# A change to a kernel

A Trainium2 kernel in Tile. Each change is traced through the code before it is run; then its result is given, and at the end why.

## The inputs

From the reference program:

~~~python
D_MODEL = 2048
BATCH = 1
SEQ = 512
DEPTH = 1
N_MIXERS = 2
GRID_W = 64
N_HEADS = 16
HEAD_DIM = D_MODEL // N_HEADS
WIN_H_MAX = 8
WIN_W = 16
CONV_WIDTH = 31
D_FF = 4 * D_MODEL
N_CONV_LAYERS = (DEPTH + N_MIXERS - 1) // N_MIXERS
N_NA_LAYERS = DEPTH // N_MIXERS
NORM_EPS = 1e-5
kernel_name = "hybrid_conformer_natten_encoder"
_drawn_inputs = setup_inputs
def setup_inputs(seed: int = 0) -> dict:
    key = jax.random.key(seed)
    ks = jax.random.split(key, 24)
    def nrm(k, shape, scale):
        return jax.random.normal(k, shape, jnp.float32) * scale
    d = D_MODEL
    return {
        "x": nrm(ks[0], (BATCH, SEQ, d), 1.0),
        "norm_mix_g": 1.0 + nrm(ks[1], (DEPTH, d), 0.02),
        "norm_ffn_g": 1.0 + nrm(ks[2], (DEPTH, d), 0.02),
        "final_norm_g": 1.0 + nrm(ks[3], (d,), 0.02),
        "conv_w_pw1": nrm(ks[4], (N_CONV_LAYERS, d, 2 * d), d ** -0.5),
        "conv_b_pw1": nrm(ks[5], (N_CONV_LAYERS, 2 * d), 0.02),
        "conv_w_dw": nrm(ks[6], (N_CONV_LAYERS, CONV_WIDTH, d), CONV_WIDTH ** -0.5),
        "conv_b_dw": nrm(ks[7], (N_CONV_LAYERS, d), 0.02),
        "conv_ln_g": 1.0 + nrm(ks[8], (N_CONV_LAYERS, d), 0.02),
        "conv_ln_b": nrm(ks[9], (N_CONV_LAYERS, d), 0.02),
        "conv_w_pw2": nrm(ks[10], (N_CONV_LAYERS, d, d), d ** -0.5),
        "conv_b_pw2": nrm(ks[11], (N_CONV_LAYERS, d), 0.02),
        "na_w_qkv": nrm(ks[12], (N_NA_LAYERS, d, 3 * d), d ** -0.5),
        "na_b_qkv": nrm(ks[13], (N_NA_LAYERS, 3 * d), 0.02),
        "na_rpb": nrm(ks[14], (N_NA_LAYERS, N_HEADS, 2 * WIN_H_MAX - 1, 2 * WIN_W - 1), 0.1),
        "na_w_o": nrm(ks[15], (N_NA_LAYERS, d, d), d ** -0.5),
        "na_b_o": nrm(ks[16], (N_NA_LAYERS, d), 0.02),
        "ffn_w_up": nrm(ks[17], (DEPTH, d, D_FF), d ** -0.5),
        "ffn_w_down": nrm(ks[18], (DEPTH, D_FF, d), D_FF ** -0.5),
    }
def setup_inputs(seed=0):
    import zlib
    import numpy as np
    out = dict(_drawn_inputs(seed))
    spreads = {}
    factors = {'norm_mix_g': 4.394,
     'norm_ffn_g': 3.32,
     'final_norm_g': 8.683,
     'conv_b_pw1': 4.394,
     'conv_ln_g': 4.199,
     'conv_ln_b': 4.88,
     'conv_b_pw2': 3.203,
     'conv_b_dw': 7.13}
    for name, (base, spread) in spreads.items():
        noise = np.random.default_rng([zlib.crc32(name.encode()), seed]).standard_normal(out[name].shape)
        drawn = base * np.exp(spread * noise) if base else spread * noise
        out[name] = __import__('jax').numpy.asarray(drawn.astype(out[name].dtype))
    for name, factor in factors.items():
        out[name] = (out[name] * factor).astype(out[name].dtype)
    return out
~~~

## The kernel

This version passes the check below. Lines that stand in the diff are not repeated here, as marked.

~~~python
from contextlib import ExitStack
import concourse.bass as bass
import concourse.tile as tile
from concourse import mybir
from concourse.masks import make_identity
from concourse._compat import with_exitstack
F32 = mybir.dt.float32
F32R = mybir.dt.float32r
AF = mybir.ActivationFunctionType
ALU = mybir.AluOpType
PSUM = bass.MemoryType.PSUM
P = 128
T = 512
D = 2048
DFF = 8192
NK = D // P
CW = 31
HALF = CW // 2
UW = T + CW - 1
EPS = 1e-5
C_GMIX, C_GFFN, C_GFIN, C_BA, C_BG, C_BDW, C_LNG, C_LNB, C_BPW2 = (16 * i for i in range(9))
# ... lines 22 to 37 stand in the diff
def conformer_layer(ctx: ExitStack, tc: tile.TileContext, xT, vecs, wdw, w1, w2, wup, wdn, outT):
    nc = tc.nc
    const = ctx.enter_context(tc.tile_pool(name="const", bufs=1))
    acts = ctx.enter_context(tc.tile_pool(name="acts", bufs=1))
    wpool = ctx.enter_context(tc.tile_pool(name="wpool", bufs=4))
    pp = ctx.enter_context(tc.tile_pool(name="pp", bufs=1, space=PSUM))
    ctx.enter_context(tc.manual_schedule(engines={mybir.EngineType.PE}))
    vec = const.tile([P, 144], F32, name="vec")
    wd = const.tile([P, NK, CW], F32, name="wd")
    ones = const.tile([P, P], F32, name="ones")
    nc.vector.memset(ones, 1.0)
    ident = const.tile([P, P], F32, name="ident")
# ... lines 50 to 55 stand in the diff
    nc.vector.memset(mhalf, -0.5)
    def col(base, k):
        return vec[:, base + k : base + k + 1]
    pieces = []
    w1v = w1.rearrange("(k p) (s c) -> p s k c", p=P, s=2)
    for j in range(NK):
        for k in range(0, NK, 4):
            pieces.append((w1v[:, :, k : k + 4, j * P : (j + 1) * P], [P, 2, 4, P]))
    n_p1 = len(pieces)
    def wide(w, r0, c0):
        pieces.append((w[r0 : r0 + 2 * P, c0 : c0 + 512].rearrange("(k p) c -> p k c", p=P), [P, 2, 512]))
    for g in range(4):
        for k in range(0, NK, 2):
            wide(w2, k * P, g * 512)
    for c in range(DFF // FF_CHUNK):
        for g in range(FF_CHUNK // 512):
            for k in range(0, NK, 2):
                wide(wup, k * P, c * FF_CHUNK + g * 512)
        for g in range(4):
            for k in range(0, FF_CHUNK // P, 2):
                wide(wdn, c * FF_CHUNK + k * P, g * 512)
    raws, prepped = {}, {}
    state = {"raw": 0, "prep": 0}
    def fetch(upto):
        while state["raw"] < min(upto, len(pieces)):
            i = state["raw"]
            src, shape = pieces[i]
            r = wpool.tile(shape, F32, tag="wr", name=f"wr{i}")
            if len(shape) == 4:
                for s in range(2):
                    nc.sync.dma_start(out=r[:, s], in_=src[:, s])
            else:
# ... lines 88 to 109 stand in the diff
        nc.tensor.matmul(out, lhsT=wl, rhs=xh, start=False, stop=stop, **kw)
# ... lines 111 to 148 stand in the diff
    for _ in range(WARM):
        nc.tensor.matmul(warm[:, 0:P], lhsT=ones, rhs=ones, start=True, stop=True)
    xg = [ph1.tile([P, 4, T], F32, tag=f"v{g}", name=f"x{g}", bufs=1) for g in range(4)]
    def load_x(k, n):
        nc.sync.dma_start(
            out=xg[k // 4][:, k % 4 : k % 4 + n, :],
            in_=xT[k * P : (k + n) * P].rearrange("(k p) t -> p k t", p=P),
        )
    nc.scalar.dma_start(out=vec, in_=vecs)
    load_x(0, 1)
    fetch(1)
    load_x(1, 1)
    load_x(2, 2)
    load_x(4, 2)
    fetch(2)
    load_x(6, 2)
    load_x(8, 4)
    fetch(3)
    load_x(12, 4)
    fetch(4)
    nc.sync.dma_start(out=wd, in_=wdw)
    ubuf = [ph1.tile([P, UW], F32, tag=f"u{i}", name=f"u{i}", bufs=1) for i in range(3)]
    for u in ubuf:
        nc.gpsimd.memset(u[:, 0:HALF], 0.0)
        nc.gpsimd.memset(u[:, HALF + T : UW], 0.0)
    def x_of(k):
        return xg[k // 4][:, k % 4, :]
    def split_scaled(pool, tag, name, src, g):
        hi = pool.tile([P, T], F32R, tag=tag[0], name=f"{name}h", bufs=1)
        lo = pool.tile([P, T], F32R, tag=tag[1], name=f"{name}l", bufs=1)
        nc.scalar.activation(out=hi, in_=src, func=AF.Copy, scale=g)
        nc.vector.scalar_tensor_tensor(
            out=lo, in0=src, scalar=g, in1=hi.bitcast(F32), op0=ALU.mult, op1=ALU.subtract
        )
        return hi, lo
    ah, al = [None] * NK, [None] * NK
    ssp = bank("x", "ssx")
    ss = ph1.tile([P, T], F32, tag="S", name="ss", bufs=1)
    for k in range(NK):
        if k % 4 == 2 or k == 0:
            prep(min((k + 2) // 4 + 1, 4))
        ah[k], al[k] = split_scaled(acts, (f"a{2 * k}", f"a{2 * k + 1}"), f"hx{k}", x_of(k), col(C_GMIX, k))
    for k in range(NK):
        sq = ph1.tile([P, T], F32, tag=("sq", "vt", "pc")[k % 3], name=f"sqx{k}")
        eng = SQ_ENG[k]
        if eng == "A":
            nc.scalar.activation(out=sq, in_=x_of(k), func=AF.Square)
        else:
            (nc.gpsimd if eng == "P" else nc.vector).tensor_mul(out=sq, in0=x_of(k), in1=x_of(k))
        if k == 0:
            nc.vector.tensor_copy(out=ssp, in_=sq)
        else:
            nc.vector.tensor_add(out=ss if k == NK - 1 else ssp, in0=sq, in1=ssp)
    def pw1(j, t0=0, n=T, more=False, hooks=None):
        pa, pg = bank("mm", f"pa{j}_{t0}")[:, 0:n], bank("mm", f"pg{j}_{t0}")[:, 0:n]
        for k in range(0, NK, 4):
            i = 4 * j + k // 4
            prep(min(i + 4, n_p1))
            wh, wl = prepped[i] if more else prepped.pop(i)
            for kk in range(4):
                if hooks and k + kk in hooks:
                    hooks[k + kk]()
                xh, xl = ah[k + kk][:, t0 : t0 + n], al[k + kk][:, t0 : t0 + n]
                for s, b in ((0, pa), (1, pg)):
                    mm3(b, wh[:, s, kk], wl[:, s, kk], xh, xl, k + kk == 0, k + kk == NK - 1)
        return pa, pg
    vg = [None] * 4
    box = {}
    def glu(j, pa, pg, t0=0):
        n = pa.shape[1]
        tg = ph1.tile([P, T], F32, tag="tg", name=f"tg{j}_{t0}", bufs=1)[:, 0:n]
        if j < PRE:
            nc.vector.tensor_mul(out=tg, in0=pg, in1=box["rmix"])
            pg = tg
# ... lines 223 to 228 stand in the diff
            pa = ta
        nc.vector.scalar_tensor_tensor(
            out=ubuf[j % 3][:, HALF + t0 : HALF + t0 + n],
            in0=pa,
            scalar=col(C_BA, j),
            in1=tg,
# ... lines 235 to 270 stand in the diff
                scalar=wd[:, j, c : c + 1],
                in1=src,
# ... lines 273 to 289 stand in the diff
            c = CW - 1 - i
            nc.tensor.matmul(
                acce[:, t0 : t0 + n],
                lhsT=box["dgw"][:, i],
                rhs=u[:, t0 + c : t0 + c + n],
                start=i == 0 and t0 == 0,
                stop=i == npe - 1,
                skip_group_check=True,
            )
    def shift():
        box["kb"] = bank("y", "kb")
        nc.tensor.matmul(box["kb"], lhsT=nmean, rhs=vg[0][:, 0, :], start=True, stop=True)
    def sums(j):
        v = vg[j // 4][:, j % 4, :]
        if j < SHIFT_FROM:
            nc.vector.tensor_add(out=v, in0=v, in1=box["kb"])
        sq = ph1.tile([P, T], F32, tag="sq", name=f"sq{j}")
        nc.scalar.activation(out=sq, in_=v, func=AF.Square)
        box[j] = (v, sq)
        if j == NK - 2:
            return
        if j == 0:
            box["S"] = ph1.tile([P, T], F32, tag="S", name="S", bufs=1)
            box["Q"] = ph1.tile([P, T], F32, tag="Q", name="Q", bufs=1)
            nc.gpsimd.tensor_copy(out=box["S"], in_=v)
            nc.gpsimd.tensor_copy(out=box["Q"], in_=sq)
        else:
            nc.gpsimd.tensor_add(out=box["S"], in0=box["S"], in1=v)
# ... lines 318 to 327 stand in the diff
        banks = pw1(j, hooks={X_AT[1]: x_sum, X_AT[2]: x_scale} if j == X_AT[0] else None)
        if j < PRE - 1:
            held = banks
            continue
        if j == PRE - 1:
            xn = ph1.tile([P, 3, T], F32, tag="xn", name="xn", bufs=1)
            for k in range(NK):
                t = xn[:, k % 3, :]
                if k % 2:
                    nc.gpsimd.tensor_mul(out=t, in0=x_of(k), in1=box["rmix"])
                else:
                    nc.vector.tensor_mul(out=t, in0=x_of(k), in1=box["rbank"])
                ah[k], al[k] = split_scaled(acts, (f"a{2 * k}", f"a{2 * k + 1}"), f"hn{k}", t, col(C_GMIX, k))
            if PRE == 2:
                glu(0, *held)
        glu(j, *banks)
        if j == 3:
            shift()
            for i in range(2):
                sums(i)
        if j >= 1:
            conv(j - 1, POOL_TAPS[j - 1])
            if j >= 3:
                sums(j - 1)
        if j == NK - 3:
            box["dgw"] = ph1.tile([P, PE_TAPS, P], F32, tag="xn", name="dgw", bufs=1)
            for i in range(PE_TAPS):
# ... lines 355 to 450 stand in the diff
    def group(nk, rows_hi, rows_lo, hooks=None, split=0):
        n = ng["n"]
        ng["n"] += 1
        banks = box["banks"] = [bank("mm" if n % 2 == 0 else "xxxy"[m], f"g{n}_{m}") for m in range(4)]
        i0 = pi["i"]
        pi["i"] += nk // 2
# ... lines 457 to 463 stand in the diff
            tok = slice(t0, t0 + w)
            order = [(kk, m) for kk in range(2) for m in range(4)]
            if w < T:
                order = [(kk, m) for m in range(4) for kk in range(2)]
            for kk, m in order:
                k = 2 * p + kk
                c = slice(m * P, (m + 1) * P)
                mm3(
                    banks[m][:, tok],
                    wh[:, kk, c],
                    wl[:, kk, c],
                    rows_hi[k][:, tok],
                    rows_lo[k][:, tok],
                    k == 0 and t0 == 0,
                    k == nk - 1,
                    skip_group_check=split > 0,
                )
        return banks
    hT = []
    gh, gl = [], []
    Q2 = None
# ... lines 485 to 491 stand in the diff
            for i in range(4):
                t = ph2.tile([P, 4, T], F32, tag=f"h{i}", name=f"h{i}", bufs=1)
                nc.sync.dma_start(out=t, in_=xT[i * 4 * P : (i + 1) * 4 * P].rearrange("(k p) t -> p k t", p=P))
                hT.append(t)
            Q2 = ph2.tile([P, T], F32, tag="Q2", name="Q2", bufs=1)
        for m in range(4):
            k = 4 * g + m
            h = hT[g][:, m, :]
            nc.vector.scalar_tensor_tensor(
                out=h, in0=banks[m], scalar=col(C_BPW2, k), in1=h, op0=ALU.add, op1=ALU.add
            )
            if g < 3:
                hi, lo = split_scaled(ph2, (f"b{2 * k}", f"b{2 * k + 1}"), f"g{k}", h, col(C_GFFN, k))
            else:
                hi, lo = split_scaled(acts, (f"a{16 + 2 * m}", f"a{17 + 2 * m}"), f"g{k}", h, col(C_GFFN, k))
            gh.append(hi)
            gl.append(lo)
            sq = ph2.tile([P, T], F32, tag="sq", name=f"sqh{k}")
            nc.scalar.activation(out=sq, in_=h, func=AF.Square)
            if k == 0:
                nc.gpsimd.tensor_copy(out=Q2, in_=sq)
            else:
# ... lines 514 to 522 stand in the diff
    Q3 = ph2.tile([P, T], F32, tag="Q2", name="Q3", bufs=1)
    for c in range(n_chunks):
        zh, zl = [], []
        for g in range(kc // 4):
            banks = group(NK, gh, gl, ffn_hooks if c == 0 and g == 0 else None)
            for m in range(4):
                k = 4 * g + m
                t = acts.tile([P, T], F32, tag=f"a{24 + k % 3}", name=f"zt{c}_{k}")
                nc.vector.scalar_tensor_tensor(
                    out=t, in0=banks[m], scalar=0.0, in1=r2, op0=ALU.max, op1=ALU.mult
                )
                z = acts.tile([P, T], F32, tag=f"a{27 + k % 3}", name=f"z{c}_{k}")
                nc.scalar.activation(out=z, in_=t, func=AF.Square)
                hi = acts.tile([P, T], F32R, tag=f"a{2 * k}", name=f"zh{c}_{k}")
                lo = acts.tile([P, T], F32R, tag=f"a{2 * k + 1}", name=f"zl{c}_{k}")
                nc.scalar.copy(out=hi, in_=z)
                nc.vector.tensor_sub(out=lo, in0=z, in1=hi.bitcast(F32))
                zh.append(hi)
                zl.append(lo)
        for g in range(4):
            end = c == n_chunks - 1
            if end and g == 3:
                break
            banks = group(kc, zh, zl)
            for m in range(4):
                k = 4 * g + m
                h = hT[g][:, m, :]
                nc.vector.tensor_add(out=h, in0=h, in1=banks[m])
                if end:
                    sq = ph2.tile([P, T], F32, tag=f"b{k}", name=f"sqo{k}", bufs=1)
                    nc.scalar.activation(out=sq, in_=h, func=AF.Square)
                    nc.scalar.activation(out=h, in_=h, func=AF.Copy, scale=col(C_GFIN, k))
                    if k == 0:
                        nc.vector.tensor_copy(out=Q3, in_=sq)
                    else:
                        nc.vector.tensor_add(out=Q3, in0=Q3, in1=sq)
# ... lines 559 to 594 stand in the diff
    fin_sum(HT)
    fin_scale(HT)
def kernel(**inputs):
    import numpy as np
    import concourse.bacc as bacc
    from concourse.bass_utils import run_bass_kernel_spmd
    a = {k: np.asarray(v) for k, v in inputs.items()}
    def cols(v):
        return v.reshape(-1, P).T
    arrays = {
        "xT": np.ascontiguousarray(a["x"][0].T),
        "vecs": np.ascontiguousarray(
            np.concatenate(
                [
                    cols(a["norm_mix_g"][0]),
                    cols(a["norm_ffn_g"][0]),
                    cols(a["final_norm_g"]),
                    cols(a["conv_b_pw1"][0]),
                    cols(a["conv_b_dw"][0]),
                    cols(a["conv_ln_g"][0]),
                    cols(a["conv_ln_b"][0]),
                    cols(a["conv_b_pw2"][0]),
                ],
                axis=1,
            )
        ),
        "wdw": np.ascontiguousarray(a["conv_w_dw"][0].reshape(CW, NK, P).transpose(2, 1, 0)),
        "w1": np.ascontiguousarray(a["conv_w_pw1"][0]),
        "w2": np.ascontiguousarray(a["conv_w_pw2"][0]),
        "wup": np.ascontiguousarray(a["ffn_w_up"][0]),
        "wdn": np.ascontiguousarray(a["ffn_w_down"][0]),
    }
    nc = bacc.Bacc("TRN2", target_bir_lowering=False, num_devices=1)
    args = [
        nc.dram_tensor(n, v.shape, mybir.dt.from_np(v.dtype), kind="ExternalInput").ap() for n, v in arrays.items()
    ]
    out = nc.dram_tensor("outT", (D, T), F32, kind="ExternalOutput").ap()
    with tile.TileContext(nc, schedule_with_timeline_sim=True) as tc:
        conformer_layer(tc, *args, out)
    r = run_bass_kernel_spmd(nc, [arrays], core_ids=[0])
    return np.ascontiguousarray(r.results[0]["outT"].T)[None]
~~~

## The check

Each version is built for the chip and then run in the instruction-level simulator with its race detector on. The run must end, and the outputs must be finite and agree with the reference within bounds. A version can fail by a data race, a semaphore race, a deadlock, NaN or inf, wrong values, a read of memory that it has not written, or a refusal by the build. The simulator fills memory that was never written with NaN and refuses most reads of bytes that still belong to an earlier tile. Tile gives a tile its slot at its first write; tiles of one tag take their slots in the order in which the code first writes them, while other ready work may be reordered; a deadlock over slots is found when the kernel is built. The race detector takes semaphore waits and drains, with what follows from them, as order. Queue order serves between TensorE's matmuls and transposes, except in the row-tile case below; on another engine it does not order a compute instruction's write after an earlier compute instruction's read, whatever the distance. It also counts as data races, when nothing orders them, two engines on one PSUM bank and 32-partition quadrant, reads included; two matmuls from different row tiles of one tiling mode into one bank and quadrant; and two Pool instructions in which different Q7 cores both read or both write the same 16 partitions, the cores being counted from each operand's start partition. A wait on an engine's compute instruction covers its earlier compute instructions. Most reads of SBUF or PSUM bytes last written under another tensor's name are refused, padding included.

## Change 1, to the kernel above

~~~diff
--- before.py
+++ after.py
@@ -22,16 +22,16 @@
 HT = T // 2
 EDGE = HT + 16
 POOL_TAPS = [5, 6] * 7 + [9]
-LAST_POOL, LAST_PE = (7, 7), (8, 11)
+LAST_POOL, LAST_PE = (7, 7), (6, 8)
 PE_TAPS = max(LAST_PE)
 PRE = 2
 SQ_ENG = "AAPAAPAAPAAPAAPA"
 SHIFT_FROM = 4
 WARM = 12
 X_AT = (1, 2, 4)
-PE_AT = (3, 7, 9)
-LN_FIRST = 3
-LN_AT = ((0, 2), (0, 3), (HT, 0))
+PE_AT = (4, 6)
+TAIL = (3, 3, 2)
+LN_AT = ((0, 3), (HT, 0))
 FF_CHUNK = 1024
 FIN_POOL = (3, 7)
 @with_exitstack
@@ -50,6 +50,9 @@
     make_identity(nc, ident)
     tiny = const.tile([P, 1], F32, name="tiny")
     nc.scalar.activation(out=tiny, in_=ones[:, 0:1], func=AF.Sigmoid)
+    invd = const.tile([P, 2], F32, name="invd")
+    nc.vector.memset(invd[:, 0:1], 1.0 / D)
+    nc.vector.memset(invd[:, 1:2], -1.0 / D)
     nmean = const.tile([P, P], F32, name="nmean")
     nc.vector.memset(nmean, -1.0 / P)
     mhalf = const.tile([P, 4], F32, name="mhalf")
@@ -88,22 +91,33 @@
                 nc.sync.dma_start(out=r, in_=src)
             raws[i] = r
             state["raw"] += 1
+    def split_hi(i):
+        shape = pieces[i][1]
+        r = raws[i]
+        hi = wpool.tile(shape, F32R, tag="wh", name=f"wh{i}")
+        lo = wpool.tile(shape, F32R, tag="wl", name=f"wl{i}")
+        prepped[i] = (hi, lo)
+        nc.scalar.copy(out=hi, in_=r)
+    def split_lo(i, eng):
+        r = raws.pop(i)
+        hi, lo = prepped[i]
+        eng.tensor_tensor(out=lo, in0=r, in1=hi.bitcast(F32), op=ALU.subtract)
     def prep(upto):
         fetch(upto + 2)
         while state["prep"] < min(upto, len(pieces)):
             i = state["prep"]
+            state["prep"] += 1
+            if i:
+                split_hi(i)
+                split_lo(i, nc.gpsimd if 1 < i < n_p1 else nc.vector)
+                continue
             shape = pieces[i][1]
             r = raws.pop(i)
-            hi = wpool.tile(shape, F32R, tag="wh", name=f"wh{i}")
-            lo = wpool.tile(shape, F32R, tag="wl", name=f"wl{i}")
-            eng = nc.gpsimd if 1 < i < n_p1 + 2 else nc.vector
-            for sl in (slice(0, 1), slice(1, 2)) if i == 0 else (slice(0, 2),):
-                nc.scalar.copy(out=hi[:, sl], in_=r[:, sl])
-                ins = eng.tensor_tensor(out=lo[:, sl], in0=r[:, sl], in1=hi[:, sl].bitcast(F32), op=ALU.subtract)
-            if n_p1 <= i < n_p1 + 4:
-                tc.keep_in_program_order(ins)
+            hi, lo = (wpool.tile(shape, F32R, tag=t, name=f"{t}{i}") for t in ("wh", "wl"))
+            for h in range(2):
+                nc.scalar.copy(out=hi[:, h], in_=r[:, h])
+                nc.vector.tensor_tensor(out=lo[:, h], in0=r[:, h], in1=hi[:, h].bitcast(F32), op=ALU.subtract)
             prepped[i] = (hi, lo)
-            state["prep"] += 1
     def mm3(out, wh, wl, xh, xl, start, stop, **kw):
         nc.tensor.matmul(out, lhsT=wh, rhs=xh, start=start, stop=False, **kw)
         nc.tensor.matmul(out, lhsT=wh, rhs=xl, start=False, stop=False, **kw)
@@ -111,38 +125,36 @@
     banks_of = {"mm": 4, "x": 3, "y": 1}
     def bank(tag, name):
         return pp.tile([P, T], F32, tag=tag, name=name, bufs=banks_of[tag])
-    def spread(r, name, pool, out=None, tag="x"):
+    def diag(r, name, pool):
         n = r.shape[1]
-        dg = pool.tile([P, n, P], F32, tag=f"diag{n}", name=f"dg_{name}", bufs=1)
+        dg = pool.tile([P, 4, P], F32, tag="diag", name=f"dg_{name}", bufs=2 if pool is ph1 else 1)[:, 0:n]
         nc.vector.tensor_tensor(
             out=dg,
             in0=ident[:, None, :].to_broadcast([P, n, P]),
             in1=r[:, :, None].to_broadcast([P, n, P]),
             op=ALU.mult,
         )
-        if out is None:
-            out = bank(tag, f"sp_{name}")[:, 0 : n * P]
+        return dg
+    def spread(dg, out):
         nc.tensor.matmul(out, lhsT=ones, rhs=dg.rearrange("p a b -> p (a b)"), start=True, stop=True)
         return out
-    def colsum(b, c0, parts, t0, n, first, last):
+    def colsum(b, c0, parts, t0, n, first, last, neg=0):
         for i, part in enumerate(parts):
             for t in range(n):
                 nc.tensor.matmul(
                     b[:, c0 + t : c0 + t + 1],
                     lhsT=part[:, t0 + t * P : t0 + (t + 1) * P],
-                    rhs=ones[:, 0:1],
+                    rhs=invd[:, neg : neg + 1],
                     start=first and i == 0 and t == 0,
                     stop=last and i == len(parts) - 1,
                     skip_group_check=True,
                 )
-    def rms_sum(parts, name, pool, t0=0, n=4, tag="x"):
-        b = bank(tag, f"cs_{name}")
-        colsum(b, 0, parts, t0, n, True, True)
+    def rms_scale(b, name, pool, n=4):
         ms = pool.tile([P, n], F32, tag=f"ms{n}", name=f"ms_{name}", bufs=2)
-        nc.vector.tensor_scalar(out=ms, in0=b[:, 0:n], scalar1=1.0 / D, scalar2=EPS, op0=ALU.mult, op1=ALU.add)
+        nc.vector.tensor_scalar_add(out=ms, in0=b[:, 0:n], scalar1=EPS)
         r = pool.tile([P, n], F32, tag=f"rr{n}", name=f"rr_{name}", bufs=2)
         nc.gpsimd.tensor_tensor(out=r, in0=ms, in1=mhalf[:, 0:n], op=ALU.pow)
-        return r
+        return diag(r, name, pool)
     p1 = ExitStack()
     ph1 = p1.enter_context(tc.tile_pool(name="ph1", bufs=2, reuse_waits="tile"))
     warm = bank("y", "warm")
@@ -223,6 +235,7 @@
         nc.scalar.activation(out=tg, in_=pg, func=AF.Sigmoid, bias=col(C_BG, j))
         if j == NK - 1 and t0:
             nc.scalar.activation(out=tiny, in_=tg[:, 0:1], func=AF.Silu)
+            split_hi(n_p1 + 3)
         if j < PRE:
             ta = ph1.tile([P, T], F32, tag="ta", name=f"ta{j}", bufs=1)
             nc.vector.tensor_mul(out=ta, in0=pa, in1=box["rmix"])
@@ -235,36 +248,34 @@
             op0=ALU.add,
             op1=ALU.mult,
         )
-    def conv(j, npool, t0=0, n=T, npe=0):
+    def conv_parts(j, npool, t0=0, n=T, npe=0):
         u = ubuf[j % 3][:, t0 : t0 + n + CW - 1]
-        pc = None
-        for c in range(npool):
+        vt = ph1.tile([P, T], F32, tag="vt", name=f"vt{j}_{t0}")[:, 0:n]
+        if t0 == 0:
+            box["chain"] = [bank("x", f"acc{j}_{i}") for i in range(2)]
+        chain = [b[:, t0 : t0 + n] for b in box["chain"]]
+        end = CW - npe
+        pc = []
+        def on_pool(c):
             pm = ph1.tile([P, T], F32, tag="pm", name=f"pm{j}_{t0}_{c}", bufs=3)[:, 0:n]
             if c == 0:
                 nc.scalar.activation(
                     out=pm, in_=u[:, 0:n], func=AF.Identity, scale=wd[:, j, 0:1], bias=col(C_BDW, j)
                 )
-            else:
-                nc.scalar.activation(out=pm, in_=u[:, c : c + n], func=AF.Copy, scale=wd[:, j, c : c + 1])
-            if pc is None:
-                pc = pm
-            else:
-                pn = ph1.tile([P, T], F32, tag="pc", name=f"pc{j}_{t0}_{c}")[:, 0:n]
-                nc.gpsimd.tensor_add(out=pn, in0=pc, in1=pm)
-                pc = pn
-        vt = ph1.tile([P, T], F32, tag="vt", name=f"vt{j}_{t0}")[:, 0:n]
-        if t0 == 0:
-            box["chain"] = [bank("x", f"acc{j}_{i}") for i in range(2)]
-        chain = [b[:, t0 : t0 + n] for b in box["chain"]]
-        end = CW - npe
-        for c in range(npool, end):
+                pc.append(pm)
+                return
+            nc.scalar.activation(out=pm, in_=u[:, c : c + n], func=AF.Copy, scale=wd[:, j, c : c + 1])
+            pn = ph1.tile([P, T], F32, tag="pc", name=f"pc{j}_{t0}_{c}")[:, 0:n]
+            nc.gpsimd.tensor_add(out=pn, in0=pc[-1], in1=pm)
+            pc.append(pn)
+        def on_vector(c):
             acc = chain[(c - npool) % 2]
             src = acc
             if c == npool and j >= SHIFT_FROM:
                 src = box["kb"][:, t0 : t0 + n]
             elif c < npool + 2:
                 nc.vector.tensor_scalar_mul(out=acc, in0=u[:, c : c + n], scalar1=wd[:, j, c : c + 1])
-                continue
+                return
             nc.vector.scalar_tensor_tensor(
                 out=acc if c < end - 1 else vt,
                 in0=u[:, c : c + n],
@@ -273,17 +284,19 @@
                 op0=ALU.mult,
                 op1=ALU.add,
             )
-        nc.vector.tensor_add(out=vt, in0=vt, in1=chain[(end - npool) % 2])
-        if j % 4 == 0 and t0 == 0:
+        def join():
+            nc.vector.tensor_add(out=vt, in0=vt, in1=chain[(end - npool) % 2])
+        return on_pool, on_vector, join, vt, pc
+    def conv(j, npool):
+        on_pool, on_vector, join, vt, pc = conv_parts(j, npool)
+        for c in range(npool):
+            on_pool(c)
+        for c in range(npool, CW):
+            on_vector(c)
+        join()
+        if j % 4 == 0:
             vg[j // 4] = ph1.tile([P, 4, T], F32, tag=f"v{j // 4}", name=f"v{j // 4}", bufs=1)
-        v = vg[j // 4][:, j % 4, t0 : t0 + n]
-        if j < NK - 1:
-            nc.gpsimd.tensor_add(out=v, in0=vt, in1=pc)
-            return
-        nc.vector.tensor_add(out=vt, in0=vt, in1=pc)
-        def merge():
-            nc.vector.tensor_add(out=v, in0=vt, in1=acce[:, t0 : t0 + n])
-        return merge
+        nc.gpsimd.tensor_add(out=vg[j // 4][:, j % 4], in0=vt, in1=pc[-1])
     def conv_pe(acce, t0, n, i0, i1, npe):
         u = ubuf[(NK - 1) % 3]
         for i in range(i0, i1):
@@ -318,10 +331,12 @@
             nc.gpsimd.tensor_add(out=box["Q"], in0=box["Q"], in1=sq)
     def x_sum():
         with tc.high_priority():
-            box["rr"] = rms_sum([ss], "mix", ph1)
+            b = bank("x", "cs_mix")
+            colsum(b, 0, [ss], 0, 4, True, True)
+            box["dg"] = rms_scale(b, "mix", ph1)
     def x_scale():
         with tc.high_priority():
-            box["rbank"] = spread(box["rr"], "mix", ph1)
+            box["rbank"] = spread(box["dg"], bank("x", "sp_mix"))
             box["rmix"] = ph1.tile([P, T], F32, name="rmix", bufs=1)
             nc.scalar.copy(out=box["rmix"], in_=box["rbank"])
     for j in range(NK - 1):
@@ -355,96 +370,164 @@
                 c = CW - 1 - i
                 nc.scalar.activation(out=box["dgw"][:, i], in_=ident, func=AF.Copy, scale=wd[:, NK - 1, c : c + 1])
     last = NK - 1
-    halves = (0, HT)
+    halves = (slice(0, HT), slice(HT, T))
     banks_a = pw1(last, 0, EDGE, more=True)
+    fetch(n_p1 + 4)
+    state["prep"] = n_p1 + 4
     glu(last, *banks_a)
     conv(last - 1, POOL_TAPS[last - 1])
     sums(last - 1)
     banks_b = pw1(last, HT, HT)
     S, Q = box["S"], box["Q"]
-    acce = bank("x", "acce")
-    merge = conv(last, LAST_POOL[0], 0, HT, LAST_PE[0])
-    conv_pe(acce, 0, HT, 0, LAST_PE[0], LAST_PE[0])
-    merge()
-    glu(last, *(b[:, EDGE - HT : HT] for b in banks_b), EDGE)
+    ordered = {mybir.EngineType.DVE, mybir.EngineType.Activation, mybir.EngineType.Pool}
+    sqlast = ph1.tile([P, T], F32, tag="sq", name="sqlast")
+    vlast = vg[last // 4][:, last % 4]
+    mus = ph1.tile([P, T], F32, name="mus", bufs=1)
+    sh = [acts.tile([P, T], F32R, tag=f"a{2 * k}", name=f"sh{k}") for k in range(NK)]
+    sl = [acts.tile([P, T], F32R, tag=f"a{2 * k + 1}", name=f"sl{k}") for k in range(NK)]
+    st = [{}, {}]
     def ln_sums(h):
-        colsum(cols, 4 * h, [S, box[last - 1][0]], halves[h], 2, h == 0, False)
-        colsum(cols, 4 * h + 2, [Q, box[last - 1][1]], halves[h], 2, False, False)
-    def ln_stats(h):
-        t0 = halves[h]
-        vlast = vg[last // 4][:, last % 4, :]
-        if h == 0:
-            box["sql"] = ph1.tile([P, T], F32, tag="sq", name="sql")
-        sq = box["sql"]
-        nc.scalar.activation(out=sq[:, t0 : t0 + HT], in_=vlast[:, t0 : t0 + HT], func=AF.Square)
-        colsum(cols, 4 * h, [vlast], t0, 2, False, True)
-        colsum(cols, 4 * h + 2, [sq], t0, 2, False, True)
-        c = cols[:, 4 * h : 4 * h + 4]
-        m2 = ph1.tile([P, 2], F32, name=f"m2{h}", bufs=1)
-        nmu = ph1.tile([P, 2], F32, name=f"nmu{h}", bufs=1)
-        nc.vector.tensor_scalar_mul(out=nmu, in0=c[:, 0:2], scalar1=-1.0 / D)
-        nc.vector.tensor_mul(out=m2, in0=nmu, in1=nmu)
-        var = ph1.tile([P, 2], F32, name=f"var{h}", bufs=1)
-        nc.vector.scalar_tensor_tensor(
-            out=var, in0=c[:, 2:4], scalar=1.0 / D, in1=m2, op0=ALU.mult, op1=ALU.subtract
+        t0 = HT * h
+        colsum(cols, 4 * h, [S, box[last - 1][0]], t0, 2, h == 0, False, 1)
+        colsum(cols, 4 * h + 2, [Q, box[last - 1][1]], t0, 2, False, False)
+    def ln_last(h):
+        t0 = HT * h
+        colsum(cols, 4 * h, [vlast], t0, 2, False, True, 1)
+        colsum(cols, 4 * h + 2, [sqlast], t0, 2, False, True)
+    def ln_square(h):
+        nc.scalar.activation(out=sqlast[:, halves[h]], in_=vlast[:, halves[h]], func=AF.Square)
+    def ln_diag_mean(h):
+        st[h]["dm"] = diag(cols[:, 4 * h : 4 * h + 2], f"mu{h}", ph1)
+    def ln_mean(h):
+        b = rstd[:, HT:T] if h == 0 else cols[:, HT:T]
+        spread(st[h]["dm"], b)
+        nc.scalar.copy(out=mus[:, halves[h]], in_=b)
+    def ln_m2(h):
+        st[h]["m2"] = ph1.tile([P, 2], F32, name=f"m2{h}", bufs=1)
+        nc.scalar.activation(out=st[h]["m2"], in_=cols[:, 4 * h : 4 * h + 2], func=AF.Square)
+    def ln_var(h):
+        st[h]["var"] = ph1.tile([P, 2], F32, name=f"var{h}", bufs=1)
+        nc.vector.tensor_sub(out=st[h]["var"], in0=cols[:, 4 * h + 2 : 4 * h + 4], in1=st[h]["m2"])
+    def ln_guard(h):
+        v = st[h]["var"]
+        nc.vector.tensor_scalar(out=v, in0=v, scalar1=0.0, scalar2=EPS, op0=ALU.max, op1=ALU.add)
+    def ln_power(h):
+        st[h]["r"] = ph1.tile([P, 2], F32, name=f"lnr{h}", bufs=1)
+        nc.gpsimd.tensor_tensor(out=st[h]["r"], in0=st[h]["var"], in1=mhalf[:, 0:2], op=ALU.pow)
+    def ln_diag_scale(h):
+        st[h]["dr"] = diag(st[h]["r"], f"lnr{h}", ph1)
+    def ln_scale(h):
+        spread(st[h]["dr"], rstd[:, halves[h]])
+    tmp = {}
+    def ln_a(k, h):
+        t = ph1.tile([P, T], F32, tag=("pc", "tg")[k % 2], name=f"lt{k}_{h}", bufs=2 - k % 2)[:, 0:HT]
+        nc.gpsimd.tensor_add(out=t, in0=vg[k // 4][:, k % 4, halves[h]], in1=mus[:, halves[h]])
+        tmp["t", k, h] = t
+    def ln_b(k, h):
+        t = ph1.tile([P, T], F32, tag=("vt", "ta")[k % 2], name=f"lu{k}_{h}", bufs=2 - k % 2)[:, 0:HT]
+        nc.vector.tensor_mul(out=t, in0=tmp["t", k, h], in1=rstd[:, halves[h]])
+        s = ph1.tile([P, T], F32, tag="pm", name=f"ls{k}_{h}", bufs=3)[:, 0:HT]
+        nc.scalar.activation(out=s, in_=t, func=AF.Silu, scale=col(C_LNG, k), bias=col(C_LNB, k))
+        nc.scalar.copy(out=sh[k][:, halves[h]], in_=s)
+        tmp["s", k, h] = s
+    def ln_c(k, h):
+        nc.vector.tensor_sub(
+            out=sl[k][:, halves[h]], in0=tmp["s", k, h], in1=sh[k][:, halves[h]].bitcast(F32)
         )
-        nc.vector.tensor_scalar(out=var, in0=var, scalar1=0.0, scalar2=EPS, op0=ALU.max, op1=ALU.add)
-        lnr = ph1.tile([P, 2], F32, name=f"lnr{h}", bufs=1)
-        nc.gpsimd.tensor_tensor(out=lnr, in0=var, in1=mhalf[:, 0:2], op=ALU.pow)
-        return nmu, lnr
-    def ln_mean(h, nmu):
-        b = rstd[:, HT:T] if h == 0 else cols[:, HT:T]
-        spread(nmu, f"mu{h}", ph1, b)
-        nc.scalar.copy(out=mus[:, halves[h] : halves[h] + HT], in_=b)
-    sh, sl = [None] * NK, [None] * NK
-    mus = ph1.tile([P, T], F32, name="mus", bufs=1)
-    def ln(k, h, on_vector):
-        tok = slice(halves[h], halves[h] + HT)
-        v = vg[k // 4][:, k % 4, tok]
-        t = ph1.tile([P, T], F32, tag="pc", name=f"lt{k}_{h}")[:, 0:HT]
-        (nc.vector if on_vector else nc.gpsimd).tensor_add(out=t, in0=v, in1=mus[:, tok])
-        t2 = ph1.tile([P, T], F32, tag="vt", name=f"lu{k}_{h}")[:, 0:HT]
-        nc.vector.tensor_mul(out=t2, in0=t, in1=rstd[:, tok])
-        s = ph1.tile([P, T], F32, tag="pm", name=f"ls{k}_{h}", bufs=3)[:, 0:HT]
-        nc.scalar.activation(out=s, in_=t2, func=AF.Silu, scale=col(C_LNG, k), bias=col(C_LNB, k))
-        if h == 0:
-            sh[k] = acts.tile([P, T], F32R, tag=f"a{2 * k}", name=f"sh{k}")
-            sl[k] = acts.tile([P, T], F32R, tag=f"a{2 * k + 1}", name=f"sl{k}")
-        nc.scalar.copy(out=sh[k][:, tok], in_=s)
-        nc.vector.tensor_sub(out=sl[k][:, tok], in0=s, in1=sh[k][:, tok].bitcast(F32))
-    npe = LAST_PE[1]
-    merge = conv(last, LAST_POOL[1], HT, HT, npe)
-    rstd = bank("x", "rstd")
-    cols = bank("y", "cols")
-    conv_pe(acce, HT, HT, 0, PE_AT[0], npe)
-    ln_sums(0)
-    ln_sums(1)
-    conv_pe(acce, HT, HT, PE_AT[0], PE_AT[1], npe)
-    with tc.high_priority():
-        nmu, lnr = ln_stats(0)
-    conv_pe(acce, HT, HT, PE_AT[1], PE_AT[2], npe)
-    with tc.high_priority():
-        ln_mean(0, nmu)
-    conv_pe(acce, HT, HT, PE_AT[2], npe, npe)
-    with tc.high_priority():
-        spread(lnr, "lnr0", ph1, rstd[:, 0:HT])
-        for k in range(LN_FIRST):
-            ln(k, 0, k < 2)
-    merge()
-    prep(n_p1 + 4)
-    for k in range(LN_FIRST, 8):
-        ln(k, 0, False)
+    def ln(k, h):
+        ln_a(k, h)
+        ln_b(k, h)
+        ln_c(k, h)
+    with tc.manual_schedule(engines=ordered):
+        acc0, acc1 = bank("mm", "acce0"), bank("x", "acce1")
+        npool, npe = LAST_POOL[0], LAST_PE[0]
+        on_pool, on_vector, join, vt, pc = conv_parts(last, npool, 0, HT, npe)
+        split_hi(n_p1)
+        for c in range(npool):
+            on_pool(c)
+            if c in (2, 4):
+                split_hi(n_p1 + c // 2)
+        for c in range(npool, CW - npe):
+            on_vector(c)
+        conv_pe(acc0, 0, HT, 0, npe, npe)
+        glu(last, *(b[:, EDGE - HT : HT] for b in banks_b), EDGE)
+        join()
+        nc.vector.tensor_add(out=vt, in0=vt, in1=pc[-1])
+        nc.vector.tensor_add(out=vlast[:, halves[0]], in0=vt, in1=acc0[:, halves[0]])
+        npool, npe = LAST_POOL[1], LAST_PE[1]
+        on_pool, on_vector, join, vt, pc = conv_parts(last, npool, HT, HT, npe)
+        for c in range(3):
+            on_pool(c)
+        ln_square(0)
+        for c in range(3, npool):
+            on_pool(c)
+        taps = list(range(npool, CW - npe))
+        def some(n):
+            for _ in range(n):
+                if taps:
+                    on_vector(taps.pop(0))
+        some(TAIL[0])
+        rstd, cols = bank("x", "rstd"), bank("y", "cols")
+        ln_sums(0)
+        ln_last(0)
+        conv_pe(acc1, HT, HT, 0, PE_AT[0], npe)
+        split_lo(n_p1, nc.vector)
+        ln_m2(0)
+        ln_diag_mean(0)
+        ln_var(0)
+        some(1)
+        ln_guard(0)
+        ln_power(0)
+        some(TAIL[1])
+        ln_mean(0)
+        conv_pe(acc1, HT, HT, PE_AT[0], PE_AT[1], npe)
+        ln_diag_scale(0)
+        ln_a(0, 0)
+        split_lo(n_p1 + 1, nc.vector)
+        ln_scale(0)
+        ln_sums(1)
+        conv_pe(acc1, HT, HT, PE_AT[1], npe, npe)
+        for k in range(8):
+            if k < 7:
+                ln_a(k + 1, 0)
+            ln_b(k, 0)
+            if k:
+                ln_c(k - 1, 0)
+            some(TAIL[2])
+            if k == 3:
+                split_lo(n_p1 + 2, nc.vector)
+            if k == 5:
+                some(99)
+                join()
+                nc.vector.tensor_add(out=vt, in0=vt, in1=pc[-1])
+                nc.vector.tensor_add(out=vlast[:, halves[1]], in0=vt, in1=acc1[:, halves[1]])
+                ln_square(1)
+        ln_c(7, 0)
+        split_lo(n_p1 + 3, nc.gpsimd)
     def second_sums():
-        box["b"] = ln_stats(1)
-    def second_mean():
-        ln_mean(1, box["b"][0])
+        ln_last(1)
+        with tc.manual_schedule(engines=ordered):
+            ln_m2(1)
+            ln_diag_mean(1)
+            ln_var(1)
+            ln_guard(1)
+            ln_power(1)
+            ln_diag_scale(1)
     def second_scale():
-        spread(box["b"][1], "lnr1", ph1, rstd[:, HT:T])
-        for k in range(8):
-            ln(k, 1, k < 2)
+        ln_mean(1)
+        ln_scale(1)
+        with tc.manual_schedule(engines=ordered):
+            ln_a(0, 1)
+            for k in range(8):
+                if k < 7:
+                    ln_a(k + 1, 1)
+                ln_b(k, 1)
+                if k:
+                    ln_c(k - 1, 1)
+            ln_c(7, 1)
         for k in range(8, NK):
             for h in range(2):
-                ln(k, h, False)
+                ln(k, h)
         p1.close()
     ng = {"n": 0}
     pi = {"i": n_p1}
@@ -457,7 +540,7 @@
         spans = [(h * HT, HT, p) for h in range(2) for p in range(split)]
         spans += [(0, T, p) for p in range(split, nk // 2)]
         for t0, w, p in spans:
-            prep(i0 + p + 3)
+            prep(i0 + p + 3 if t0 or w == T else min(i0 + p + 3, i0 + split))
             if hooks and (t0, p) in hooks:
                 hooks[t0, p]()
             wh, wl = prepped[i0 + p]
@@ -485,7 +568,7 @@
     for g in range(4):
         hooks = {}
         if g == 0:
-            hooks = {LN_AT[0]: second_sums, LN_AT[1]: second_mean, LN_AT[2]: second_scale}
+            hooks = {LN_AT[0]: second_sums, LN_AT[1]: second_scale}
         banks = group(NK, sh, sl, hooks, split=4 if g == 0 else 0)
         if g == 0:
             ph2 = ctx.enter_context(tc.tile_pool(name="ph2", bufs=2, reuse_waits="tile"))
@@ -514,9 +597,11 @@
                 nc.gpsimd.tensor_add(out=Q2, in0=Q2, in1=sq)
     r2 = const.tile([P, T], F32, name="r2")
     def ffn_sum():
-        box["rr"] = rms_sum([Q2], "ffn", ph2)
+        b = bank("x", "cs_ffn")
+        colsum(b, 0, [Q2], 0, 4, True, True)
+        box["dg"] = rms_scale(b, "ffn", ph2)
     def ffn_scale():
-        nc.scalar.copy(out=r2, in_=spread(box["rr"], "ffn", ph2))
+        nc.scalar.copy(out=r2, in_=spread(box["dg"], bank("x", "sp_ffn")))
     ffn_hooks = {(0, 3): ffn_sum, (0, 5): ffn_scale}
     n_chunks = DFF // FF_CHUNK
     kc = FF_CHUNK // P
@@ -559,36 +644,45 @@
     sqs = [ph2.tile([P, T], F32, tag=f"b{12 + m}", name=f"sqo{12 + m}", bufs=1) for m in range(4)]
     def finish(t0):
         tok = slice(t0, t0 + HT)
-        for m in range(4):
-            h = hT[3][:, m, tok]
-            nc.vector.tensor_add(out=h, in0=h, in1=box["banks"][m][:, tok])
-            nc.scalar.activation(out=sqs[m][:, tok], in_=h, func=AF.Square)
-            nc.scalar.activation(out=h, in_=h, func=AF.Copy, scale=col(C_GFIN, 12 + m))
+        with tc.manual_schedule(engines=ordered):
+            for m in range(4):
+                h = hT[3][:, m, tok]
+                nc.vector.tensor_add(out=h, in0=h, in1=box["banks"][m][:, tok])
+                nc.scalar.activation(out=sqs[m][:, tok], in_=h, func=AF.Square)
+                if t0 == 0 and m:
+                    nc.vector.tensor_add(out=Q3[:, tok], in0=Q3[:, tok], in1=sqs[m - 1][:, tok])
             if t0 == 0:
-                nc.vector.tensor_add(out=Q3[:, tok], in0=Q3[:, tok], in1=sqs[m][:, tok])
+                nc.vector.tensor_add(out=Q3[:, tok], in0=Q3[:, tok], in1=sqs[3][:, tok])
+            for m in range(4):
+                h = hT[3][:, m, tok]
+                nc.scalar.activation(out=h, in_=h, func=AF.Copy, scale=col(C_GFIN, 12 + m))
     def fin_sum(t0=0):
-        box["rr"] = rms_sum([Q3] if t0 == 0 else [Q3] + sqs, f"fin{t0}", ph2, t0, 2, "mm")
+        b = bank("mm", f"cs_fin{t0}")
+        colsum(b, 0, [Q3] if t0 == 0 else [Q3] + sqs, t0, 2, True, True)
+        with tc.manual_schedule(engines=ordered):
+            box["dg"] = rms_scale(b, f"fin{t0}", ph2, 2)
     def fin_scale(t0=0):
         tok = slice(t0, t0 + HT)
-        rf = spread(box["rr"], f"fin{t0}", ph2, tag="mm")
+        rf = spread(box["dg"], bank("mm", f"sp_fin{t0}")[:, 0:HT])
         rfs = ph2.tile([P, T], F32, tag="sq", name=f"rfs{t0}")[:, 0:HT]
-        nc.scalar.copy(out=rfs, in_=rf)
-        for gg in range(4):
-            for k2 in range(0, 4, 2):
-                h2 = hT[gg][:, k2 : k2 + 2, tok]
-                if 2 * gg + k2 // 2 in FIN_POOL:
+        with tc.manual_schedule(engines=ordered):
+            nc.scalar.copy(out=rfs, in_=rf)
+            for i in range(8):
+                h2 = hT[i // 2][:, i % 2 * 2 : i % 2 * 2 + 2, tok]
+                if i in FIN_POOL:
                     nc.gpsimd.tensor_mul(out=h2, in0=h2, in1=rfs[:, None, :].to_broadcast([P, 2, HT]))
                 else:
                     nc.vector.tensor_mul(out=h2, in0=h2, in1=rf[:, None, :].to_broadcast([P, 2, HT]))
+        for i in range(8):
             nc.sync.dma_start(
-                out=outT[4 * gg * P : 4 * (gg + 1) * P, tok].rearrange("(k p) t -> p k t", p=P),
-                in_=hT[gg][:, :, tok],
+                out=outT[2 * i * P : 2 * (i + 1) * P, tok].rearrange("(k p) t -> p k t", p=P),
+                in_=hT[i // 2][:, i % 2 * 2 : i % 2 * 2 + 2, tok],
             )
     group(
         kc,
         zh,
         zl,
-        {(HT, 0): lambda: finish(0), (HT, 2): fin_sum, (HT, 3): fin_scale},
+        {(HT, 0): lambda: finish(0), (HT, 1): fin_sum, (HT, 2): fin_scale},
         split=kc // 2,
     )
     finish(HT)
~~~

### Trace

1. Hunks in order.
- Constants: LAST_PE (6, 8), PE_AT (4, 6), TAIL (3, 3, 2), LN_AT ((0, 3), (HT, 0)); PE_TAPS drops from 11 to 8.
- `invd`: a const [P,2] holding 1/D and -1/D.
- `prep` is split into `split_hi`/`split_lo` on tags wr, wh, wl.
- `spread` becomes `diag` (tag "diag") plus `spread(dg, out)`; `colsum` uses `invd`; `rms_sum` becomes `rms_scale`.
- `glu` gains `split_hi(n_p1 + 3)`.
- `conv` is rebuilt from `conv_parts` closures; `conv_pe`'s body is untouched.
- `x_sum`/`x_scale` take their "x" banks explicitly.
- The tail is rewritten: manual order on DVE, Activation and Pool; `acc0` in "mm", `acc1` in "x", `rstd` in "x", `cols` in "y".
- `group`'s prep bound, the g == 0 hooks, the ffn sums and the final output by pairs change.

2. Scale of `colsum`. Columns are now means: S with neg=1 gives -mean, Q gives E[v²]. `ln_m2` squares -mean, and `ln_var` subtracts it from `cols[:, 4h+2:4h+4]`. `mus` is the spread of -mean and `ln_a` adds it. For rms, `tensor_scalar_add` of EPS to a mean is right. `ln_var` has one PSUM tensor input (`cols`) and one SBUF input (`m2`), which is legal. The arithmetic agrees with the old form.

3. Weight pieces across the tail. n_p1 = 16*4 = 64. After `banks_a`, pieces 60..63 hold the four wh and four wl slots. `fetch(68)` puts 64..67 in the four wr slots, and state["prep"] becomes 68, so `pw1(last, HT, HT)` prepares nothing and pops 60..63. `split_hi` then runs for 64, at c=2 for 65, at c=4 for 66, and in `glu(..., EDGE)` for 67. `split_lo` runs for 64, 65, 66, 67 in order. wh64 waits for the matmuls of piece 60 in `banks_b`, which lie earlier on the tensor queue. In `group`, t0=0 has min(64+p+3, 68), so nothing new is prepared there; the fetches of 68 and 69 wait for `split_lo(64)` and `split_lo(65)`. The chain of these tags has no loop.

4. "diag" tag: bufs=2 in ph1. dm0 is read by `ln_mean(0)`, dr0 by `ln_scale(0)`, dm1 and dr1 by `second_scale`. dm1 needs dm0's slot and dr1 needs dr0's slot, both read before on the tensor queue. The tag itself makes no cycle. It holds 2 × 2 KiB where diag4 and diag2 held 3 KiB, a growth too small to sum.

5. Second-half taps. npool = 7, npe = 8, end = 23, so the vector taps are 7..22, 16 of them. TAIL[0] takes 3, `some(1)` takes 1, TAIL[1] takes 3: 7 done before the loop. The loop takes two each at k = 0, 1, 2, 3 and the last at k = 4. The last tap, c=22, writes `vt`, and `join` at k == 5 reads `chain[(23-7)%2]` = chain[0]. c=22 itself used chain[1]. The tap arithmetic is sound, and the taps of `conv_pe` are c = 30-i for i in 0..7, that is 23..30. All 31 taps are covered.

6. "y" tag, one bank. Who holds `kb` when `cols` is wanted? For j = 15 the tap c == npool reads `box["kb"][:, t0:t0+n]`; its second-half read is the first trip of `some(TAIL[0])`, placed ahead of anything on the vector engine that needs `cols`. `cols` is first written by `ln_sums(0)`. That slot is obtainable.

7. "x" tag: `banks_of = {"mm": 4, "x": 3, "y": 1}` is unchanged, so three slots. Which tiles of it live at once in the tail?
- acc15_0 and acc15_1: `if t0 == 0: box["chain"] = [bank("x", ...) ...]`, and the HT half reuses them through `box["chain"]`.
- acce1: `acc0, acc1 = bank("mm", "acce0"), bank("x", "acce1")`, first written by `conv_pe(acc1, HT, HT, 0, PE_AT[0], npe)`, last read by the add into `vlast[:, halves[1]]` at k == 5.
- rstd: `rstd, cols = bank("x", "rstd"), ...`, first written in `ln_mean(0)` by `spread(st[h]["dm"], rstd[:, HT:T])`.

That is four tiles. Could one of the first three be released before rstd's first write? Tensor order is fixed by the outer manual schedule: acce1's first taps, then `ln_mean(0)`'s spread. So acce1 has its slot first.

8. Releases, followed on the vector queue, now in program order under `ordered`. At k = 0: `ln_b(0, 0)` does `tensor_mul(..., in1=rstd[:, halves[h]])`, then `some(2)` issues taps 14 and 15. Even taps less npool use alternate chain banks, so both chain banks are still read and written after `ln_b(0, 0)`. chain[1] is last read at tap 22, at k == 4. chain[0] is last read by `join` at k == 5. acce1 is read only after that `join`. Hence every slot release in tag "x" follows `ln_b(0, 0)` on this queue.
`ln_b(0, 0)` needs rstd written by `ln_scale(0)`, and also `mus`, from rstd's other half through `ln_mean(0)`. rstd cannot be written before a slot is released. The ring is: rstd's slot → chain or acce1 release → vector taps, join and vlast add → `ln_b(0, 0)` → rstd. Nothing in the printed lines opens it.

9. Did the old form need four as well? There `acce` was one bank in "x" for both halves, and the vector taps of the half were all issued from `conv(last, LAST_POOL[1], ...)` before any `ln`. The chain banks were released without rstd, so rstd took a chain slot. The interleaving through `some(TAIL[2])` is what removes that exit.

10. Accumulate bits of acce1, briefly. `conv_pe` has `start=i == 0 and t0 == 0`; for acc1 t0 is HT, so no start is ever given in that bank. The PSUM page of the Trainium skill says a matmul without the first flag adds where the bit is set. `sp_mix` set bits over a whole bank in "x", and later vector chain writes leave them set. If acce1 falls on that bank, stale values are added. This would be a second fault, dependent on the bank, and only met if the program could run.

11. Final part. `finish(0)` scales h after Square and leaves Q3 summed over all four; for t0 = HT the four `sqs` go through `colsum`. The output pairs cover 2*i*P for i = 0..7, matching `hT[i // 2]`. Nothing fails there.

12. Weighing. The slot ring on "x" holds on every schedule, because both the tensor and vector orders are fixed, and it is met while slots are given out at the build. The missing start comes later and may depend on the bank. The forecast is a deadlock over PSUM slots, with `rstd` waiting.

Verdict before the run: it deadlocks (chance of passing: 4 in 100).

### Result

The version deadlocked.

~~~text
DeadlockException: Deadlock detected!
Tile wh68_4002 (needed by I-4004, InstTensorCopy from kernel.py::100) is waiting for a slot of tag 'wh' of pool 'wpool' (bufs=4); all of that tag's slots are held by wh64_3401, wh65_3414, wh66_3425, wh67_3463.
Tile rstd_3501 (needed by I-3533, InstMatmult from kernel.py::139) is waiting for a slot of tag 'x' of pool 'pp' (bufs=3); all of that tag's slots are held by acc15_0_3399, acc15_1_3400, acce1_3397.
Tile wr70_4000 (needed by I-4001, InstDMACopy from kernel.py::91) is waiting for a slot of tag 'wr' of pool 'wpool' (bufs=4); all of that tag's slots are held by wr66_3192, wr67_3194, wr68_3635, wr69_3661.
If the tiles on a line above must be live at the same time, raise bufs= for their tag or give some of them another tag.
  line 726, in kernel: with tile.TileContext(nc, schedule_with_timeline_sim=True) as tc:
~~~

## Trying a fix

Steps 7 and 8 found this: `rstd_3501` needs a slot of `x`, held by `acc15_0`, `acc15_1` and `acce1`. A repair must keep `acce1` out of `x`; `mm` has retired `banks_a`. Step 10's missing start in `conv_pe` is mended too.

~~~diff
--- before.py
+++ after.py
@@ -306,5 +306,5 @@
                 lhsT=box["dgw"][:, i],
                 rhs=u[:, t0 + c : t0 + c + n],
-                start=i == 0 and t0 == 0,
+                start=i == 0,
                 stop=i == npe - 1,
                 skip_group_check=True,
@@ -440,5 +440,5 @@
         ln_c(k, h)
     with tc.manual_schedule(engines=ordered):
-        acc0, acc1 = bank("mm", "acce0"), bank("x", "acce1")
+        acc0, acc1 = bank("mm", "acce0"), bank("mm", "acce1")
         npool, npe = LAST_POOL[0], LAST_PE[0]
         on_pool, on_vector, join, vt, pc = conv_parts(last, npool, 0, HT, npe)
~~~

`acce0` and `acce1` take the two `mm` slots of `banks_a`, leaving `x` with two chain banks and `rstd`. The first group's fourth bank may wait for the add at `k == 5`, which needs nothing from that group. Each accumulator now starts once, at tap 0; the second call for `acc1` begins at tap 4. The risks left are a cycle on the `pc` or `vt` slots, the SBUF total, or a race hidden by the deadlock; the slot orders counted look open. Chance of passing: 80 in 100.

The patched version passed the check.

The run confirms that three `x` slots and four `mm` slots serve the tail once `acce1` is in `mm`; the patched version was not run on a chip. This cures the fault and keeps the interleaving. Keeping `acce1` out of `x` is not the only repair: by the slot rule, vector taps, `join` and the `acc1` add issued ahead of `ln_b(0, 0)` would also let a holder go, but that gives the interleaving up. Nor is it certain that `acce1` takes a slot of `banks_a`: its first taps follow `ln_last(0)` on the tensor queue, which needs the read of `acc0` and the last `glu`, so by then any `mm` slot may serve. It gives up some freedom: the first group's fourth bank may wait for the `vlast` add at `k == 5`. `start=i == 0` was not tested alone, so no run proves it necessary, and no other printed place needs the same mend. By the rule of the written-bits it matters in `mm` too: if `acce1` takes a slot of `banks_a`, whose matmuls wrote columns 0 to 271, a missing start would add to old values in columns 256 to 271.

## Why change 1 failed

A tile waiting for a slot must find some holder whose last use does not depend on that tile. Here `ln_b(0, 0)`, which reads `rstd`, stands on the fixed vector order ahead of the last taps, the `join` and the `acc1` add, which hold the last uses of all three holders in the message. Before the change, `acce` served both halves from one bank, and `conv(last, LAST_POOL[1], HT, HT, npe)` issued the second half's vector taps ahead of the first `ln`, so a chain bank came free without `rstd`.

On a chip. The build stops while the instructions are being ordered, so no program exists and nothing reaches a chip.

The trace in hindsight. The forecast was right. Steps 7 and 8 decided it and hold: four tiles for three slots, with nine of the 16 second-half vector taps left to the loop. Step 3's wh and wr tags also stand in the message, but likely only downstream, since the passing run left those lines alone. Step 10's missing start on `acce1` was never run; whether it would have given wrong values depends on the bank and stays open, and the patched version has `start=i == 0`. Step 9's account of the old release order fits the pass of that kernel but is not tested by itself.

To carry over. When a manual order interleaves a new consumer with unfinished accumulation, count the live tiles of each PSUM tag at the new tile's first write, and check that some holder's last use does not depend on the new tile, neither through data nor through a fixed order on any engine.
